# A change to a kernel

A Trainium2 kernel in raw Bass. Each change is traced through the code before it is run; then its result is given, and at the end why.

## The inputs

From the reference program:

~~~python
D_MODEL = 1024
BATCH = 1
SEQ = 256
DEPTH = 2
HEAD_DIM = 64
N_HEADS = D_MODEL // HEAD_DIM
D_FF = 4 * D_MODEL
N_MIXERS = 2
MOBA_BLOCK = 256
MOBA_TOPK = 3
MOBA_Q_CHUNK = 8
SB_Q_BLOCK = 128
REL_BUCKETS = 32
REL_MAX_DIST = 128
LN_EPS = 1e-5
DEEPNORM_ALPHA = (2.0 * DEPTH) ** 0.25
DEEPNORM_BETA = (8.0 * DEPTH) ** -0.25
kernel_name = "moba_stickbreaking_deepnorm_hybrid"
_drawn_inputs = setup_inputs
def setup_inputs(seed: int = 0) -> dict:
    key = jax.random.key(seed)
    ks = jax.random.split(key, 10)
    D = D_MODEL
    x = jax.random.normal(ks[0], (BATCH, SEQ, D), jnp.float32)
    rel_bias = 0.5 * jax.random.normal(ks[1], (REL_BUCKETS, N_HEADS), jnp.float32)
    col_scale = jnp.concatenate([jnp.ones((2 * D,), jnp.float32),
                                 jnp.full((D,), DEEPNORM_BETA, jnp.float32)])
    w_qkv = jax.random.normal(ks[2], (DEPTH, D, 3 * D), jnp.float32) * (D ** -0.5) * col_scale
    w_o = jax.random.normal(ks[3], (DEPTH, D, D), jnp.float32) * (D ** -0.5) * DEEPNORM_BETA
    ln_mix_g = 1.0 + 0.02 * jax.random.normal(ks[4], (DEPTH, D), jnp.float32)
    ln_mix_b = 0.02 * jax.random.normal(ks[5], (DEPTH, D), jnp.float32)
    w_up = jax.random.normal(ks[6], (DEPTH, D, D_FF), jnp.float32) * (D ** -0.5) * DEEPNORM_BETA
    w_down = jax.random.normal(ks[7], (DEPTH, D_FF, D), jnp.float32) * (D_FF ** -0.5) * DEEPNORM_BETA
    ln_ffn_g = 1.0 + 0.02 * jax.random.normal(ks[8], (DEPTH, D), jnp.float32)
    ln_ffn_b = 0.02 * jax.random.normal(ks[9], (DEPTH, D), jnp.float32)
    return {"x": x, "rel_bias": rel_bias, "w_qkv": w_qkv, "w_o": w_o,
            "ln_mix_g": ln_mix_g, "ln_mix_b": ln_mix_b, "w_up": w_up, "w_down": w_down,
            "ln_ffn_g": ln_ffn_g, "ln_ffn_b": ln_ffn_b}
def setup_inputs(seed=0):
    import zlib
    import numpy as np
    out = dict(_drawn_inputs(seed))
    spreads = {}
    factors = {'rel_bias': 3.674}
    for name, (base, spread) in spreads.items():
        noise = np.random.default_rng([zlib.crc32(name.encode()), seed]).standard_normal(out[name].shape)
        drawn = base * np.exp(spread * noise) if base else spread * noise
        out[name] = __import__('jax').numpy.asarray(drawn.astype(out[name].dtype))
    for name, factor in factors.items():
        out[name] = (out[name] * factor).astype(out[name].dtype)
    return out
~~~

## The kernel

This version passes the check below. Parts that the changes do not touch are left out, as marked.

~~~python
import math
from contextlib import ExitStack
import numpy as np
import concourse.bass as bass
from concourse import mybir
D = 1024
SEQ = 256
DEPTH = 2
HEADS = 16
DH = D // HEADS
FF = 4 * D
BUCKETS = 32
MAX_DIST = 128
EPS = 1e-5
ALPHA = (2.0 * DEPTH) ** 0.25
QK_SCALE = DH ** -0.5
BIG = 1.0e30
P = 128
TT = SEQ // P
KT = D // P
HG = 4
GROUPS = HEADS // HG
GC = HG * DH
FC = 256
CHUNKS = FF // FC
SLOTS = 4
UNIT = KT * GC
PROJ_UNITS = 3 * GROUPS
ATT_UNITS = PROJ_UNITS + GROUPS
LAYER_UNITS = ATT_UNITS + 2 * CHUNKS
TRIPS = (CHUNKS - 2) // 2
ACC = 0
PROJ = 2
UP = 4
UP0 = 0
SCORE = 4
PT = 6
OUT = 7
XT = 4
ROWS1 = slice(0, 256)
ROWS0 = slice(256, 384)
SW = 384
def bucket_starts():
    n = np.arange(SEQ)
    exact = BUCKETS // 2
    large = exact + (np.log(np.maximum(n, 1) / exact) / math.log(MAX_DIST / exact)
                     * (BUCKETS - exact)).astype(int)
    b = np.where(n < exact, n, np.minimum(large, BUCKETS - 1))
    return [int(np.argmax(b == i)) for i in range(BUCKETS)] + [SEQ]
def used_before_step(j):
    if j < HEADS - HG:
        return 3 + (3 * j) // HG
    return PROJ_UNITS + min(2, (j - (HEADS - HG)) // 2)
def split_plan():
    plan, done = [], 6
    for j in range(HEADS + 2):
        free = min(used_before_step(j) + SLOTS - 1, ATT_UNITS)
        plan.append(list(range(done, free)))
        done = max(done, free)
    assert done == ATT_UNITS
    return plan
def build(nc, x, rel_bias, w_qkv, w_o, ln_mix_g, ln_mix_b, w_up, w_down, ln_ffn_g, ln_ffn_b, out):
    F32, F32R = mybir.dt.float32, mybir.dt.float32r
    ACT = mybir.ActivationFunctionType
    ALU = mybir.AluOpType
    AX = mybir.AxisListType
    with ExitStack() as ctx:
        def sb(name, shape, dt=F32):
            return ctx.enter_context(nc.sbuf_tensor(name, shape, dt))
        def sem(name):
            return ctx.enter_context(nc.semaphore(name))
# ... lines 72 to 90 left out
        mask = sb("mask", [P, SW])
        ident = sb("ident", [P, P])
        relT = sb("relT", [HEADS, BUCKETS])
        by_dist = sb("by_dist", [HEADS, SW])
        gb_in = sb("gb_in", [8 * KT, P])
        gbT = sb("gbT", [P, 8 * KT])
        negmax = sb("negmax", [P, 2, 2])
        sums = sb("sums", [P, 2, 2])
        rinv = sb("rinv", [P, 2, 2])
        stats = sb("stats", [P, TT, 2, 6])
        mv = sb("mv", [P, TT, 2])
        veps = sb("veps", [P, TT])
        lnv = sb("lnv", [P, TT])
        rs0 = sb("rs0", [P, TT])
        nt = sb("nt", [P, TT, 2])
        rstd = sb("rstd", [P, TT])
        nmr = sb("nmr", [P, 1])
        ps = ctx.enter_context(nc.psum_tensor("ps", [P, 8, 512], F32))
        dist_dram = nc.dram_tensor("dist_dram", (HEADS, SW), F32, kind="Internal")
        bias = bias_rows[:, :].rearrange("p (h k) -> p h k", h=HEADS)
        gb_rows = bias_rows[:, :].rearrange("p (a d) -> p a d", a=4)
        raw_loaded = [sem(f"raw_loaded{s}") for s in range(SLOTS)]
        hi_done = sem("hi_done")
        lo_done = sem("lo_done")
        unit_used = sem("unit_used")
# ... lines 116 to 124 left out
        dve_own = sem("dve_own")
        act_own = sem("act_own")
        gbT_psum = sem("gbT_psum")
        gbT_ready = sem("gbT_ready")
        xhat0_ready = sem("xhat0_ready")
        xhat1_ready = sem("xhat1_ready")
        xT_psum = sem("xT_psum")
        xT0_hi = sem("xT0_hi")
        xT0_ready = sem("xT0_ready")
        xT32_ready = sem("xT32_ready")
        xT_ready = sem("xT_ready")
        h_ready = sem("h_ready")
        var_ready = sem("var_ready")
        rs0_ready = sem("rs0_ready")
        rstd_ready = sem("rstd_ready")
        piece_loaded = [sem(f"piece_loaded{q}") for q in range(4)]
        piece_hi = sem("piece_hi")
        piece_lo = sem("piece_lo")
        qkv_hi_ready = sem("qkv_hi_ready")
        qkv_ready = sem("qkv_ready")
        score_done = sem("score_done")
        z_ready = sem("z_ready")
        logit_ready = sem("logit_ready")
# ... lines 148 to 158 left out
        acc_done = sem("acc_done")
        y0_ready = sem("y0_ready")
        y1_ready = sem("y1_ready")
        def f32(ap):
            return ap.bitcast(F32)
        class Own:
            def __init__(self, s):
                self.s, self.n, self.shift = s, 0, 0
            def mark(self, ins):
                ins.then_inc(self.s, 1)
                self.n += 1
            def wait(self, eng):
                eng.wait_ge(self.s, self.n + self.shift)
        def uT(t, c):
            return t[:, c % 2, 0, :].rearrange("p (k s) -> p k s", k=FC // P)
        SPLITS = split_plan()
        A_STEPS = HEADS + 2
        block = ctx.enter_context(nc.Block())
        @block.sync
        def _(sp):
            for t in range(TT):
                sp.dma_start(h[:, t, :], x[0, t * P:(t + 1) * P, :]).then_inc(x_loaded[t], 16)
            first = w_qkv[0].rearrange("(q k p) n -> q p k n", p=P, q=4)
            for q in range(4):
                sp.dma_start(w_raw[:, 0, q * 512:(q + 1) * 512].rearrange("p (k n) -> p k n", k=2),
                             first[q, :, :, 0:GC]).then_inc(piece_loaded[q], 16)
            def load(n, slot, src, shape, always=False):
                if always or n >= SLOTS:
                    sp.wait_ge(lo_done, n - SLOTS + 1)
                dst = w_raw[:, slot, :].rearrange("p (k n) -> p k n", k=shape)
                sp.dma_start(dst, src).then_inc(raw_loaded[slot], 16)
            for l in range(DEPTH):
                n0 = l * LAYER_UNITS
                qkv_l = w_qkv[l].rearrange("(k p) (w n) -> p k w n", p=P, w=3)
                o_l = w_o[l].rearrange("(g k p) n -> p g k n", p=P, g=GROUPS)
                up_l = w_up[l].rearrange("(k p) n -> p k n", p=P)
                down_l = w_down[l].rearrange("(k p) n -> p k n", p=P)
                for m in range(1 if l == 0 else 0, PROJ_UNITS):
                    g, w = divmod(m, 3)
                    load(n0 + m, m % SLOTS, qkv_l[:, :, w, g * GC:(g + 1) * GC], KT)
                for g in range(GROUPS):
                    m = PROJ_UNITS + g
                    load(n0 + m, m % SLOTS, o_l[:, g], GC // P)
                def load_up(n, slot, c):
                    load(n, slot, up_l[:, :, bass.ds(c * FC, FC)], KT, True)
                def load_down(n, slot, c):
                    load(n, slot, down_l[:, bass.ds(c * (FC // P), FC // P), :], FC // P, True)
                f0 = n0 + ATT_UNITS
                load_up(f0, 0, 0)
                with sp.Fori(0, TRIPS) as i:
                    load_up(f0 + 1 + 4 * i, 1, 2 * i + 1)
                    load_down(f0 + 2 + 4 * i, 2, 2 * i)
                    load_up(f0 + 3 + 4 * i, 3, 2 * i + 2)
                    load_down(f0 + 4 + 4 * i, 0, 2 * i + 1)
                load_up(f0 + 29, 1, CHUNKS - 1)
                load_down(f0 + 30, 2, CHUNKS - 2)
                load_down(f0 + 31, 3, CHUNKS - 1)
            for q in range(2 * TT):
                t, s = divmod(q, 2)
                half = slice(s * 512, (s + 1) * 512)
                sp.wait_ge(y1_ready if t else y0_ready, s + 1)
                sp.dma_start(out[0, t * P:(t + 1) * P, half], h[:, t, half]).then_inc(out_stored, 16)
            sp.wait_ge(out_stored, 16 * 2 * TT)
        @block.gpsimd
        def _(pool):
            own = Own(pool_own)
            own.mark(pool.memset(ident[:, :], 0.0))
            own.mark(pool.memset(mask[:, :], 0.0))
            own.mark(pool.memset(by_dist[:, :], -BIG))
            pool.dma_start(relT[:, :], rel_bias.rearrange("b h -> h b"),
                           allow_slow_non_contiguous=True).then_inc(rel_loaded, 16)
            own.wait(pool)
            pool.affine_select(out=ident[:, :], in_=ident[:, :], compare_op=ALU.not_equal, fill=1.0,
                               base=0, pattern=[[-1, P]], channel_multiplier=1).then_inc(const_ready, 1)
            diag = mask[:, P:SW].rearrange("p (a k) -> p a k", a=2)
            pool.affine_select(out=diag, in_=diag, compare_op=ALU.is_gt, fill=-BIG,
                               base=0, pattern=[[0, 2], [-1, P]], channel_multiplier=1).then_inc(const_ready, 1)
            pool.wait_ge(rel_loaded, 16)
            starts = bucket_starts()
            exact = BUCKETS // 2
            own.mark(pool.tensor_copy(by_dist[:, P - 1:P - 1 + exact], relT[:, 0:exact]))
            for b in range(exact, BUCKETS):
                lo, hi = starts[b], starts[b + 1]
                own.mark(pool.tensor_copy(by_dist[:, P - 1 + lo:P - 1 + hi],
                                          relT[:, b:b + 1].to_broadcast([HEADS, hi - lo])))
            own.wait(pool)
            pool.dma_start(dist_dram.ap(), by_dist[:, :]).then_inc(dist_stored, 16)
            pool.wait_ge(dist_stored, 16)
            pool.dma_start(bias, bass.AP(dist_dram, 0, [[1, P], [SW, HEADS], [1, SEQ]])).then_inc(bias_loaded, 16)
            def split_lo(n, slot):
                pool.wait_ge(hi_done, n)
                pool.wait_ge(lo_done, n)
                pool.tensor_tensor(w_lo[:, slot, :], w_raw[:, slot, :], f32(w_hi[:, slot, :]),
                                   ALU.subtract).then_inc(lo_done, 1)
            for l in range(DEPTH):
                split_lo(l * LAYER_UNITS + ATT_UNITS, 0)
                split_lo(l * LAYER_UNITS + ATT_UNITS + 1, 1)
                if l == 0:
                    pool.wait_ge(z_ready, HEADS)
                else:
                    pool.wait_ge(h_ready, 2 * TT)
                for a, v in enumerate((ln_mix_g, ln_mix_b, ln_ffn_g, ln_ffn_b)):
                    pool.dma_start(gb_rows[:, a, :], bass.AP(v.tensor, l * D, [[0, P], [1, D]])).then_inc(rows_loaded, 16)
                pool.wait_ge(rows_loaded, 64 * (l + 1))
                for s in range(2):
                    ln = 2 * l + s + 1
                    if ln == 2 * DEPTH:
                        for c in range(2):
                            half = slice(c * 512, (c + 1) * 512)
                            pool.wait_ge(xhat0_ready, 2 * (ln - 1) + c + 1)
                            own.mark(pool.tensor_tensor(h[:, 0, half], h[:, 0, half], gb_rows[:, 2, half], ALU.mult))
                            own.wait(pool)
                            pool.tensor_tensor(h[:, 0, half], h[:, 0, half], gb_rows[:, 3, half],
                                               ALU.add).then_inc(y0_ready, 1)
                        break
                    if s == 1:
                        split_lo((l + 1) * LAYER_UNITS + 1, 1)
                    pool.wait_ge(xT_psum, 4 * (ln + 1))
                    for t in range(TT):
                        own.mark(pool.tensor_tensor(h[:, t, :], h[:, t, :], gb_rows[:, 2 * s, :], ALU.mult))
                        own.wait(pool)
                        pool.tensor_tensor(h[:, t, :], h[:, t, :], gb_rows[:, 2 * s + 1, :],
                                           ALU.add).then_inc(h_ready, 1)
        @block.scalar
        def _(act):
            own = Own(act_own)
            act.preload_act_table_set("natural_log_exp_and_others")
            for a, v in enumerate((ln_mix_g, ln_mix_b, ln_ffn_g, ln_ffn_b)):
                act.dma_start(gb_in[a * 2 * KT:(a + 1) * 2 * KT, :],
                              v.rearrange("l (k p) -> (l k) p", p=P)).then_inc(gb_loaded, 16)
            def split_hi(n, slot, always=False, uses=None):
                act.wait_ge(raw_loaded[slot], uses if uses is not None else 16 * (n // SLOTS + (slot > 0)))
                if always or n >= SLOTS:
                    act.wait_ge(unit_used, n - SLOTS + 1)
                act.copy(w_hi[:, slot, :], w_raw[:, slot, :]).then_inc(hi_done, 1)
            def split_piece(q):
                act.wait_ge(piece_loaded[q], 16)
                part = slice(q * 512, (q + 1) * 512)
                act.copy(w_hi[:, 0, part], w_raw[:, 0, part]).then_inc(piece_hi, 1)
            def xT_evac(ln):
                if ln == 0:
                    for q in range(KT // 2):
                        act.wait_ge(xT_psum, q + 1)
                        act.copy(xT_hi[:, 2 * q:2 * q + 2, :].rearrange("p k s -> p (k s)"),
                                 ps[:, XT + q, :]).then_inc(xT0_hi, 1)
                        split_piece(q)
                    return
                for k in range(KT):
                    if k % 2 == 0:
                        act.wait_ge(xT_psum, 4 * ln + k // 2 + 1)
                    if k >= 2 or ln >= 2:
                        act.wait_ge(xT_ready, 8 * (ln - 1) + k - 1)
                    src = ps[:, XT + k // 2, (k % 2) * SEQ:(k % 2 + 1) * SEQ]
                    if ln == 1 and k == 0:
                        act.wait_ge(gbT_ready, 1)
                    l, s = divmod(ln - 1, 2)
                    col = 4 * s * KT + l * KT + k
                    gain, offs = gbT[:, col:col + 1], gbT[:, col + 2 * KT:col + 2 * KT + 1]
                    act.activation(xT32[:, k % 2, :], src, ACT.Identity, bias=offs,
                                   scale=gain).then_inc(xT32_ready, 1)
            def ln_rstd(ln):
                for t in range(TT):
                    act.wait_ge(var_ready, TT * (ln - 1) + t + 1)
                    own.mark(act.activation(lnv[:, t:t + 1], veps[:, t:t + 1], ACT.Ln))
                    own.wait(act)
                    act.activation(rs0[:, t:t + 1], lnv[:, t:t + 1], ACT.Exp, scale=-0.5).then_inc(rs0_ready, 1)
                    if t == 0:
                        act.wait_ge(rstd_ready, ln)
                        for c in range(2):
                            half = h[:, 0, c * 512:(c + 1) * 512]
                            act.activation(half, half, ACT.Identity, bias=nmr[:, :],
                                           scale=rstd[:, 0:1]).then_inc(xhat0_ready, 1)
            def qkv_evac(l, g, w):
                m = 3 * g + w
                act.wait_ge(unit_used, LAYER_UNITS * l + m + 1)
                if g >= 2:
                    act.wait_ge(pv_done, HEADS * l + HG * (g - 1))
                act.activation(qkv_hi[:, g % 2, w, :], ps[:, PROJ + m % 2, :], ACT.Copy,
                               scale=QK_SCALE if w == 0 else 1.0).then_inc(qkv_hi_ready, 1)
            def exp_part(l, j):
                hd = HEADS * l + j
# ... lines 340 to 348 left out
                else:
                    act.activation(pj, zj, ACT.Exp).then_inc(exp_done, 1)
            def softplus_part(l, j):
                hd = HEADS * l + j
# ... lines 353 to 358 left out
                own.mark(act.activation(pj, zj, ACT.Abs))
                own.wait(act)
                own.mark(act.activation(pj, pj, ACT.Exp, scale=-1.0))
                own.wait(act)
                act.activation(pj, pj, ACT.Ln, bias=1.0).then_inc(soft_done, 1)
            def pT_evac(l, j):
                hd = HEADS * l + j
                act.wait_ge(pT_psum, hd + 1)
                if j >= 2:
                    act.wait_ge(pv_done, hd - 1)
                act.copy(pT_hi[:, j % 2, :], ps[:, PT, 0:SW]).then_inc(pT_hi_ready, 1)
            def o_evac(l, j):
                hd = HEADS * l + j
                rows = slice(DH * (j % 2), DH * (j % 2) + DH)
                act.wait_ge(pv_done, hd + 1)
                act.copy(oT_hi[rows, j // 2, :], ps[rows, OUT, 0:SEQ]).then_inc(oT_hi_ready, 1)
            def relu_evac(k, l, c, first=False):
                act.wait_ge(unit_used, LAYER_UNITS * l + ATT_UNITS + (1 if first else 2 * c))
                if not first:
                    act.wait_ge(uT_ready, CHUNKS * l + c)
                act.activation(relu[:, k, :], ps[:, UP0 if first else UP + k, :], ACT.Relu).then_inc(relu_ready, 1)
            xT_evac(0)
            for n in range(1, SLOTS):
                split_hi(n, n)
            for l in range(DEPTH):
                n0 = l * LAYER_UNITS
                qkv_evac(l, 0, 0)
                split_hi(n0 + 4, 0)
                qkv_evac(l, 0, 1)
                split_hi(n0 + 5, 1)
                qkv_evac(l, 0, 2)
                evac = 3
                for j in range(A_STEPS):
                    if l == 1 and j >= 2:
                        pT_evac(l, j - 2)
                    for m in SPLITS[j]:
                        split_hi(n0 + m, m % SLOTS)
# ... lines 396 to 443 left out
        def _(dve):
            own = Own(dve_own)
            def split_lo(n, slot):
                dve.wait_ge(hi_done, n)
                dve.tensor_tensor(w_lo[:, slot, :], w_raw[:, slot, :], f32(w_hi[:, slot, :]),
                                  ALU.subtract).then_inc(lo_done, 1)
            def split_piece(q):
                dve.wait_ge(piece_hi, q + 1)
                part = slice(q * 512, (q + 1) * 512)
                dve.tensor_tensor(w_lo[:, 0, part], w_raw[:, 0, part], f32(w_hi[:, 0, part]),
                                  ALU.subtract).then_inc(piece_lo if q < 3 else lo_done, 1)
            def xT_evac(ln):
                if ln == 0:
                    for q in range(KT // 2):
                        pair = [t[:, 2 * q:2 * q + 2, :].rearrange("p k s -> p (k s)") for t in (xT_hi, xT_lo)]
                        dve.wait_ge(xT0_hi, q + 1)
                        dve.tensor_tensor(pair[1], ps[:, XT + q, :], f32(pair[0]),
                                          ALU.subtract).then_inc(xT0_ready, 1)
                        split_piece(q)
                    return
                for k in range(KT):
                    dve.wait_ge(xT32_ready, 8 * (ln - 1) + k + 1)
                    own.mark(dve.tensor_copy(xT_hi[:, k, :], xT32[:, k % 2, :]))
                    own.wait(dve)
                    dve.tensor_tensor(xT_lo[:, k, :], xT32[:, k % 2, :], f32(xT_hi[:, k, :]),
                                      ALU.subtract).then_inc(xT_ready, 1)
            def norm(ln):
                def add(t, s):
                    hs = h[:, t, s * 512:(s + 1) * 512]
                    if t == 0 and s == 0 and ln >= 2:
                        dve.wait_ge(h_ready, TT * (ln - 1))
                    if 2 * t + s < 3:
                        dve.wait_ge(acc_done, 3 * (ln - 1) + 2 * t + s + 1)
                    else:
                        l, ffn = divmod(ln - 1, 2)
                        dve.wait_ge(unit_used, LAYER_UNITS * l + (LAYER_UNITS if ffn else ATT_UNITS))
                    own.mark(dve.scalar_tensor_tensor(hs, hs, ALPHA, ps[:, ACC + 2 * t + s, :],
                                                      ALU.mult, ALU.add))
                def measure(t, s):
                    own.wait(dve)
                    own.mark(dve.bn_stats(stats[:, t, s, :], h[:, t, s * 512:(s + 1) * 512]))
                def variance(t):
                    own.wait(dve)
                    own.mark(dve.bn_aggr(mv[:, t, :], stats[:, t, :, :]))
                    own.wait(dve)
                    dve.tensor_scalar(veps[:, t:t + 1], mv[:, t, 1:2], EPS, None,
                                      ALU.add).then_inc(var_ready, 1)
                def inverse_root(t):
                    dve.wait_ge(rs0_ready, TT * (ln - 1) + t + 1)
                    r0, v = rs0[:, t:t + 1], veps[:, t:t + 1]
                    own.mark(dve.scalar_tensor_tensor(nt[:, t, 0:1], r0, v, r0, ALU.mult, ALU.mult))
                    own.wait(dve)
                    own.mark(dve.scalar_tensor_tensor(nt[:, t, 1:2], nt[:, t, 0:1], 3.0, r0, ALU.subtract, ALU.mult))
                    own.wait(dve)
                    own.mark(dve.tensor_scalar(rstd[:, t:t + 1], nt[:, t, 1:2], -0.5, None, ALU.mult))
                    if t == 0:
                        dve.scalar_tensor_tensor(nmr[:, :], mv[:, 0, 0:1], 0.5, nt[:, 0, 1:2],
                                                 ALU.mult, ALU.mult).then_inc(rstd_ready, 1)
                def finish_tile1():
                    for s in range(2):
                        half = slice(s * 512, (s + 1) * 512)
                        row = h[:, 1, half]
                        if ln < 2 * DEPTH:
                            if s == 0:
                                inverse_root(1)
                                own.wait(dve)
                            dve.tensor_scalar(row, row, mv[:, 1, 0:1], rstd[:, 1:2],
                                              ALU.subtract, ALU.mult).then_inc(xhat1_ready, 1)
                        else:
                            own.mark(dve.scalar_tensor_tensor(row, row, mv[:, 1, 0:1], gb_rows[:, 2, half],
                                                              ALU.subtract, ALU.mult))
                            if s == 0:
                                inverse_root(1)
                            own.wait(dve)
                            dve.scalar_tensor_tensor(row, row, rstd[:, 1:2], gb_rows[:, 3, half],
                                                     ALU.mult, ALU.add).then_inc(y1_ready, 1)
                if ln == 2 * DEPTH:
                    dve.wait_ge(rows_loaded, 64 * DEPTH)
                add(0, 0)
                measure(0, 0)
                add(0, 1)
                measure(0, 1)
                variance(0)
                add(1, 0)
                inverse_root(0)
                measure(1, 0)
                add(1, 1)
                measure(1, 1)
                variance(1)
                finish_tile1()
            def qkv_evac(l, g, w):
                m = 3 * g + w
                dve.wait_ge(qkv_hi_ready, PROJ_UNITS * l + m + 1)
                dve.scalar_tensor_tensor(qkv_lo[:, g % 2, w, :], ps[:, PROJ + m % 2, :],
                                         QK_SCALE if w == 0 else 1.0, f32(qkv_hi[:, g % 2, w, :]),
                                         ALU.mult, ALU.subtract).then_inc(qkv_ready, 1)
            def scores(l, j):
                hd = HEADS * l + j
# ... lines 542 to 545 left out
                if l == 0:
# ... lines 547 to 551 left out
                    dve.scalar_tensor_tensor(zj[:, ROWS0], s[:, ROWS0], 1.0, rev0, ALU.mult,
                                             ALU.add).then_inc(z_ready, 1)
                    own.wait(dve)
                    dve.reduce_max(negmax[:, j % 2, 0:1], zj[:, ROWS1], AX.X, negate=True)
                    dve.wait_ge(z_ready, hd + 1)
                    dve.reduce_max(negmax[:, j % 2, 1:2], zj[:, ROWS0], AX.X, negate=True).then_inc(logit_ready, 1)
                else:
                    if j == 0:
                        dve.wait_ge(const_ready, 2)
                    dve.scalar_tensor_tensor(zj, s, 1.0, mask[:, :], ALU.mult, ALU.add).then_inc(z_ready, 1)
            def normalise(l, j):
                hd = HEADS * l + j
                dve.wait_ge(exp_done, hd + 1)
                own.mark(dve.reciprocal(rinv[:, j % 2, :], sums[:, j % 2, :]))
                own.wait(dve)
                for i, rows in enumerate((ROWS1, ROWS0)):
                    pj = p[:, j % 2, rows]
                    dve.tensor_scalar(pj, pj, rinv[:, j % 2, i:i + 1], None, ALU.mult).then_inc(prob_ready, 1)
            def stick(l, j):
                hd = HEADS * l + j
                zj, pj = z[:, j % 2, :], p[:, j % 2, :]
                dve.wait_ge(soft_done, j + 1)
                for rows in (ROWS1, ROWS0):
                    n = rows.stop - rows.start
                    back = bass.AP(p, (j % 2) * SW + rows.stop - 1, [[2 * SW, P], [-1, n]])
                    back_relu = bass.AP(relu, (j % 2) * 512 + rows.stop - 1, [[2 * 512, P], [-1, n]])
                    back_sum = bass.AP(cum, rows.stop - 1, [[SW, P], [-1, n]])
                    own.mark(dve.tensor_tensor_scan(back_sum, back_relu, back, 0.0, ALU.add, ALU.add))
                own.wait(dve)
                dve.tensor_tensor(zj, zj, cum[:, :], ALU.subtract).then_inc(logit_ready, 1)
            def pT_evac(l, j):
                hd = HEADS * l + j
                dve.wait_ge(pT_hi_ready, hd + 1)
                dve.tensor_tensor(pT_lo[:, j % 2, :], ps[:, PT, 0:SW], f32(pT_hi[:, j % 2, :]),
                                  ALU.subtract).then_inc(pT_ready, 1)
            def o_evac(l, j):
                hd = HEADS * l + j
                rows = slice(DH * (j % 2), DH * (j % 2) + DH)
                dve.wait_ge(oT_hi_ready, hd + 1)
                dve.tensor_tensor(oT_lo[rows, j // 2, :], ps[rows, OUT, 0:SEQ], f32(oT_hi[rows, j // 2, :]),
                                  ALU.subtract).then_inc(oT_ready, 1)
            def square(k, l, c):
                dve.wait_ge(relu_ready, CHUNKS * l + c + 1)
                own.mark(dve.tensor_tensor(u[:, :], relu[:, k, :], relu[:, k, :], ALU.mult))
                own.wait(dve)
                own.mark(dve.tensor_copy(qkv_hi[:, k, 0, :], u[:, :]))
                own.wait(dve)
                dve.tensor_tensor(qkv_lo[:, k, 0, :], u[:, :], f32(qkv_hi[:, k, 0, :]),
                                  ALU.subtract).then_inc(uT_ready, 1)
            xT_evac(0)
            for n in range(1, SLOTS):
                split_lo(n, n)
            dve.wait_ge(gbT_psum, 1)
            dve.tensor_copy(gbT[:, :], ps[:, OUT, 0:8 * KT]).then_inc(gbT_ready, 1)
            for l in range(DEPTH):
                n0 = l * LAYER_UNITS
                qkv_evac(l, 0, 0)
                split_lo(n0 + 4, 0)
                qkv_evac(l, 0, 1)
                split_lo(n0 + 5, 1)
                qkv_evac(l, 0, 2)
                evac = 3
                for j in range(A_STEPS):
                    if j < HEADS:
                        scores(l, j)
                    if l == 1:
                        if 1 <= j <= HEADS:
# ... lines 619 to 657 left out
                square(1, l, CHUNKS - 1)
                norm(2 * l + 2)
                if l + 1 < DEPTH:
                    xT_evac(2 * l + 2)
                    dve.wait_ge(lo_done, f0 + 34)
                    split_lo(f0 + 34, 2)
                    split_lo(f0 + 35, 3)
        @block.tensor
        def _(pe):
            PASSES = ((0, 0), (0, 1), (1, 0))
            xT, w, qkv, oT, pT = (xT_hi, xT_lo), (w_hi, w_lo), (qkv_hi, qkv_lo), (oT_hi, oT_lo), (pT_hi, pT_lo)
            def transposes(ln):
                for t in range(TT):
                    for k in range(KT):
                        if ln == 0 and k == 0:
                            pe.wait_ge(x_loaded[t], 16)
                        if ln >= 1 and k % 4 == 0:
                            pe.wait_ge(xhat1_ready if t else xhat0_ready, 2 * (ln - 1) + k // 4 + 1)
                        o = (k % 2) * SEQ + t * P
                        mm = pe.transpose(ps[:, XT + k // 2, o:o + P], h[:, t, k * P:(k + 1) * P], ident[:, :])
                        if t == TT - 1 and k % 2 == 1:
                            mm.then_inc(xT_psum, 1)
            def feature_major(slot, bank, k, ln):
                wk = [t[:, slot, :].rearrange("p (k n) -> p k n", k=KT) for t in w]
                if ln == 0:
# ... lines 683 to 691 left out
                return mm
            def token_major(slot, bank, k):
                wk = [t[:, slot, :].rearrange("p (k n) -> p k n", k=KT) for t in w]
                for t in range(TT):
                    for i, (a, b) in enumerate(PASSES):
                        mm = pe.matmul(ps[:, bank, t * GC:(t + 1) * GC], xT[a][:, k, t * P:(t + 1) * P],
                                       wk[b][:, k, :], start=(k == 0 and t == 0 and i == 0),
                                       stop=(k == KT - 1 and i == 2), skip_group_check=True)
                return mm
            def proj(l, m, k):
# ... lines 702 to 707 left out
                if k == 0:
                    if m >= 2:
                        pe.wait_ge(qkv_ready, PROJ_UNITS * l + m - 1)
                if which < 2:
                    mm = feature_major(m % SLOTS, PROJ + m % 2, k, 2 * l if m == 0 else None)
                else:
                    mm = token_major(m % SLOTS, PROJ + m % 2, k)
                if k == KT - 1:
                    mm.then_inc(unit_used, 1)
            def sum_part(slot, src, k_src, k, t, first, last, halves=(0, 1)):
                wk = [x[:, slot, :].rearrange("p (k n) -> p k n", k=FC // P) for x in w]
                for s in halves:
                    for i, (a, b) in enumerate(PASSES):
                        mm = pe.matmul(ps[:, ACC + 2 * t + s, :], src[a][:, k_src, t * P:(t + 1) * P],
                                       wk[b][:, k, s * 512:(s + 1) * 512],
                                       start=(first and i == 0), stop=(last and i == 2))
                return mm
            def o_slice(l, g, k, t, halves=(0, 1), last=False, used=False):
                pe.wait_ge(lo_done, l * LAYER_UNITS + PROJ_UNITS + g + 1)
                pe.wait_ge(oT_ready, HEADS * l + HG * g + 2 * (k + 1))
                if t == 1:
                    pe.wait_ge(qkv_ready, PROJ_UNITS * (l + 1))
                mm = sum_part((PROJ_UNITS + g) % SLOTS, oT, 2 * g + k, k, t, g == 0 and k == 0, last, halves)
                if used:
                    mm.then_inc(unit_used, 1)
                return mm
            def o_finish(l):
                o_slice(l, 2, 0, 1)
                for s in range(2):
                    o_slice(l, 3, 1, 0, (s,), last=True).then_inc(acc_done, 1)
                for s in range(2):
                    o_slice(l, 2, 1, 1, (s,), used=(s == 1))
                    o_slice(l, 3, 0, 1, (s,))
                    o_slice(l, 3, 1, 1, (s,), last=True).then_inc(unit_used if s else acc_done, 1)
            def last_units(units):
                for slot, src, k0, waits in units:
                    for which, count in waits:
                        pe.wait_ge(which, count)
                    final = slot == units[-1][0]
                    for s in range(2):
                        for k in range(2):
                            mm = sum_part(slot, src, k0 + k, k, 0, False, final and k == 1, halves=(s,))
                        if final:
                            mm.then_inc(acc_done, 1)
                for s in range(2):
                    for slot, src, k0, _ in units:
                        final = slot == units[-1][0]
                        for k in range(2):
                            mm = sum_part(slot, src, k0 + k, k, 1, False, final and k == 1, halves=(s,))
                        if s == 1:
                            mm.then_inc(unit_used, 1)
                    if s == 0:
                        mm.then_inc(acc_done, 1)
            def attend_scores(l, j):
                hd = HEADS * l + j
                par, tile, r0 = (j // HG) % 2, (j % HG) // 2, DH * (j % 2)
                if j % HG == 0:
                    pe.wait_ge(qkv_ready, PROJ_UNITS * l + 3 * (j // HG) + 2)
                if j >= 2:
                    pe.wait_ge(z_ready, hd - 1)
                q = [t[r0:r0 + DH, par, 0, tile * SEQ:(tile + 1) * SEQ] for t in qkv]
                kk = [t[r0:r0 + DH, par, 1, tile * SEQ:(tile + 1) * SEQ] for t in qkv]
                for cols, t, nk in ((ROWS1, 1, SEQ), (ROWS0, 0, P)):
                    for i, (a, b) in enumerate(PASSES):
                        mm = pe.matmul(ps[:, SCORE + j % 2, cols], q[a][:, t * P:(t + 1) * P], kk[b][:, 0:nk],
                                       start=(i == 0), stop=(i == 2))
                mm.then_inc(score_done, 1)
            def attend_transpose(l, j):
                hd = HEADS * l + j
                if l == 0:
                    pe.wait_ge(prob_ready, 2 * (j + 1))
                else:
                    pe.wait_ge(exp_done, hd + 1)
                if hd >= 1:
                    pe.wait_ge(pT_ready, hd)
                pj = p[:, j % 2, :]
                for dst, src in ((0, 256), (128, 0), (256, 128)):
                    mm = pe.transpose(ps[:, PT, dst:dst + P], pj[:, src:src + P], ident[:, :])
                mm.then_inc(pT_psum, 1)
            def attend_values(l, j):
                hd = HEADS * l + j
                par, pair = (j // HG) % 2, (j % HG) // 2
                pe.wait_ge(pT_ready, hd + 1)
                if j % HG == 0:
                    pe.wait_ge(qkv_ready, PROJ_UNITS * l + 3 * (j // HG) + 3)
                if hd >= 1:
                    pe.wait_ge(oT_ready, hd)
# ... lines 795 to 800 left out
            def up(l, c, n, slot, bank, ln=None, wait_bank=True):
                pe.wait_ge(lo_done, n + 1)
                if wait_bank:
                    pe.wait_ge(relu_ready, CHUNKS * l + c - 1)
                for k in range(KT):
                    mm = feature_major(slot, bank, k, ln)
                mm.then_inc(unit_used, 1)
            def down(l, c, n, slot, par, first=False):
                pe.wait_ge(lo_done, n + 1)
                pe.wait_ge(uT_ready, CHUNKS * l + c + 1)
                src = [uT(t, par) for t in qkv]
                for k in range(2):
                    for t in range(TT):
                        mm = sum_part(slot, src, k, k, t, first and k == 0, False)
                mm.then_inc(unit_used, 1)
# ... lines 816 to 829 left out
                    def fill():
                        if j < HEADS - HG:
                            for _ in range(2):
                                proj(l, *next(ksteps))
                        else:
                            part = next(slices, None)
                            if part is not None:
                                o_slice(l, *part, used=part[1:] == (1, 1))
# ... lines 838 to 877 left out
INS = ["x", "rel_bias", "w_qkv", "w_o", "ln_mix_g", "ln_mix_b", "w_up", "w_down", "ln_ffn_g", "ln_ffn_b"]
def kernel(**inputs):
# ... lines 880 to 885 left out
    for name in INS:
        a = _np.ascontiguousarray(inputs[name])
        arrays[f"in_{name}_dram"] = a
        args.append(nc.dram_tensor(f"in_{name}_dram", a.shape, _mybir.dt.from_np(a.dtype), kind="ExternalInput").ap())
    args.append(nc.dram_tensor("out_0_dram", (1, SEQ, D), _mybir.dt.float32, kind="ExternalOutput").ap())
# ... lines 891 to 894 left out
~~~

## The check

Each version is built for the chip and then run in the instruction-level simulator with its race detector on. The run must end, and the outputs must be finite and agree with the reference within bounds. A version can fail by a data race, a semaphore race, a deadlock, NaN or inf, wrong values, a read of memory that it has not written, or a refusal by the build. The simulator fills memory that was never written with NaN and refuses most reads of bytes that still belong to an earlier tile.

## Change 1, to the kernel above

~~~diff
--- before.py
+++ after.py
@@ -14,6 +14,9 @@
 EPS = 1e-5
 ALPHA = (2.0 * DEPTH) ** 0.25
 QK_SCALE = DH ** -0.5
+HALVES = [slice(c, c + 512) for c in (0, 512)]
+QUARTERS = [slice(c, c + 256) for c in range(0, D, 256)]
+ACC_PARTS = 4
 BIG = 1.0e30
 P = 128
 TT = SEQ // P
@@ -97,12 +100,13 @@
         negmax = sb("negmax", [P, 2, 2])
         sums = sb("sums", [P, 2, 2])
         rinv = sb("rinv", [P, 2, 2])
-        stats = sb("stats", [P, TT, 2, 6])
+        stats = sb("stats", [P, TT, 4, 6])
         mv = sb("mv", [P, TT, 2])
-        veps = sb("veps", [P, TT])
+        v4 = sb("v4", [P, TT])
         lnv = sb("lnv", [P, TT])
-        rs0 = sb("rs0", [P, TT])
-        nt = sb("nt", [P, TT, 2])
+        half_r0 = sb("half_r0", [P, TT])
+        newton = sb("newton", [P, TT])
+        norm_const = sb("norm_const", [P, 2])
         rstd = sb("rstd", [P, TT])
         nmr = sb("nmr", [P, 1])
         ps = ctx.enter_context(nc.psum_tensor("ps", [P, 8, 512], F32))
@@ -134,8 +138,9 @@
         xT32_ready = sem("xT32_ready")
         xT_ready = sem("xT_ready")
         h_ready = sem("h_ready")
+        norm_const_ready = sem("norm_const_ready")
         var_ready = sem("var_ready")
-        rs0_ready = sem("rs0_ready")
+        half_r0_ready = sem("half_r0_ready")
         rstd_ready = sem("rstd_ready")
         piece_loaded = [sem(f"piece_loaded{q}") for q in range(4)]
         piece_hi = sem("piece_hi")
@@ -222,6 +227,8 @@
         @block.gpsimd
         def _(pool):
             own = Own(pool_own)
+            pool.memset(norm_const[:, 0:1], EPS).then_inc(norm_const_ready, 1)
+            pool.memset(norm_const[:, 1:2], -math.log(2.0)).then_inc(norm_const_ready, 1)
             own.mark(pool.memset(ident[:, :], 0.0))
             own.mark(pool.memset(mask[:, :], 0.0))
             own.mark(pool.memset(by_dist[:, :], -BIG))
@@ -318,10 +325,13 @@
                                    scale=gain).then_inc(xT32_ready, 1)
             def ln_rstd(ln):
                 for t in range(TT):
+                    if ln == 1 and t == 0:
+                        act.wait_ge(norm_const_ready, 2)
                     act.wait_ge(var_ready, TT * (ln - 1) + t + 1)
-                    own.mark(act.activation(lnv[:, t:t + 1], veps[:, t:t + 1], ACT.Ln))
+                    own.mark(act.activation(lnv[:, t:t + 1], mv[:, t, 1:2], ACT.Ln, bias=norm_const[:, 0:1]))
                     own.wait(act)
-                    act.activation(rs0[:, t:t + 1], lnv[:, t:t + 1], ACT.Exp, scale=-0.5).then_inc(rs0_ready, 1)
+                    act.activation(half_r0[:, t:t + 1], lnv[:, t:t + 1], ACT.Exp, scale=-0.5,
+                                   bias=norm_const[:, 1:2]).then_inc(half_r0_ready, 1)
                     if t == 0:
                         act.wait_ge(rstd_ready, ln)
                         for c in range(2):
@@ -378,11 +388,13 @@
                     act.wait_ge(uT_ready, CHUNKS * l + c)
                 act.activation(relu[:, k, :], ps[:, UP0 if first else UP + k, :], ACT.Relu).then_inc(relu_ready, 1)
             xT_evac(0)
-            for n in range(1, SLOTS):
-                split_hi(n, n)
+            split_hi(1, 1)
+            split_hi(2, 2)
             for l in range(DEPTH):
                 n0 = l * LAYER_UNITS
                 qkv_evac(l, 0, 0)
+                if l == 0:
+                    split_hi(3, 3)
                 split_hi(n0 + 4, 0)
                 qkv_evac(l, 0, 1)
                 split_hi(n0 + 5, 1)
@@ -468,36 +480,36 @@
                     dve.tensor_tensor(xT_lo[:, k, :], xT32[:, k % 2, :], f32(xT_hi[:, k, :]),
                                       ALU.subtract).then_inc(xT_ready, 1)
             def norm(ln):
-                def add(t, s):
-                    hs = h[:, t, s * 512:(s + 1) * 512]
-                    if t == 0 and s == 0 and ln >= 2:
+                def add(t, cols, count):
+                    hs = h[:, t, cols]
+                    if count == 1 and ln >= 2:
                         dve.wait_ge(h_ready, TT * (ln - 1))
-                    if 2 * t + s < 3:
-                        dve.wait_ge(acc_done, 3 * (ln - 1) + 2 * t + s + 1)
+                    if count <= ACC_PARTS:
+                        dve.wait_ge(acc_done, ACC_PARTS * (ln - 1) + count)
                     else:
                         l, ffn = divmod(ln - 1, 2)
                         dve.wait_ge(unit_used, LAYER_UNITS * l + (LAYER_UNITS if ffn else ATT_UNITS))
-                    own.mark(dve.scalar_tensor_tensor(hs, hs, ALPHA, ps[:, ACC + 2 * t + s, :],
-                                                      ALU.mult, ALU.add))
-                def measure(t, s):
+                    bank = ps[:, ACC + 2 * t + cols.start // 512, cols.start % 512:(cols.stop - 1) % 512 + 1]
+                    own.mark(dve.scalar_tensor_tensor(hs, hs, ALPHA, bank, ALU.mult, ALU.add))
+                def measure(t, group, cols):
                     own.wait(dve)
-                    own.mark(dve.bn_stats(stats[:, t, s, :], h[:, t, s * 512:(s + 1) * 512]))
+                    own.mark(dve.bn_stats(stats[:, t, group, :], h[:, t, cols]))
                 def variance(t):
                     own.wait(dve)
-                    own.mark(dve.bn_aggr(mv[:, t, :], stats[:, t, :, :]))
+                    dve.bn_aggr(mv[:, t, :], stats[:, t, 0:2 * (t + 1), :]).then_inc(var_ready, 1)
+                    dve.wait_ge(var_ready, TT * (ln - 1) + t + 1)
+                    own.mark(dve.tensor_scalar(v4[:, t:t + 1], mv[:, t, 1:2], EPS, -4.0, ALU.add, ALU.mult))
+                def inverse_root(t):
+                    dve.wait_ge(half_r0_ready, TT * (ln - 1) + t + 1)
                     own.wait(dve)
-                    dve.tensor_scalar(veps[:, t:t + 1], mv[:, t, 1:2], EPS, None,
-                                      ALU.add).then_inc(var_ready, 1)
-                def inverse_root(t):
-                    dve.wait_ge(rs0_ready, TT * (ln - 1) + t + 1)
-                    r0, v = rs0[:, t:t + 1], veps[:, t:t + 1]
-                    own.mark(dve.scalar_tensor_tensor(nt[:, t, 0:1], r0, v, r0, ALU.mult, ALU.mult))
+                    r = half_r0[:, t:t + 1]
+                    own.mark(dve.scalar_tensor_tensor(newton[:, t:t + 1], r, v4[:, t:t + 1], r, ALU.mult, ALU.mult))
                     own.wait(dve)
-                    own.mark(dve.scalar_tensor_tensor(nt[:, t, 1:2], nt[:, t, 0:1], 3.0, r0, ALU.subtract, ALU.mult))
-                    own.wait(dve)
-                    own.mark(dve.tensor_scalar(rstd[:, t:t + 1], nt[:, t, 1:2], -0.5, None, ALU.mult))
+                    own.mark(dve.scalar_tensor_tensor(rstd[:, t:t + 1], newton[:, t:t + 1], 3.0, r,
+                                                      ALU.add, ALU.mult))
                     if t == 0:
-                        dve.scalar_tensor_tensor(nmr[:, :], mv[:, 0, 0:1], 0.5, nt[:, 0, 1:2],
+                        own.wait(dve)
+                        dve.scalar_tensor_tensor(nmr[:, :], mv[:, 0, 0:1], -1.0, rstd[:, 0:1],
                                                  ALU.mult, ALU.mult).then_inc(rstd_ready, 1)
                 def finish_tile1():
                     for s in range(2):
@@ -519,16 +531,17 @@
                                                      ALU.mult, ALU.add).then_inc(y1_ready, 1)
                 if ln == 2 * DEPTH:
                     dve.wait_ge(rows_loaded, 64 * DEPTH)
-                add(0, 0)
-                measure(0, 0)
-                add(0, 1)
-                measure(0, 1)
+                for i in range(2):
+                    add(0, HALVES[i], i + 1)
+                    measure(0, i, HALVES[i])
                 variance(0)
-                add(1, 0)
+                add(1, HALVES[0], 3)
                 inverse_root(0)
-                measure(1, 0)
-                add(1, 1)
-                measure(1, 1)
+                for i in range(2):
+                    measure(1, i, QUARTERS[i])
+                for i in (2, 3):
+                    add(1, QUARTERS[i], i + 2)
+                    measure(1, i, QUARTERS[i])
                 variance(1)
                 finish_tile1()
             def qkv_evac(l, g, w):
@@ -599,13 +612,15 @@
                 dve.tensor_tensor(qkv_lo[:, k, 0, :], u[:, :], f32(qkv_hi[:, k, 0, :]),
                                   ALU.subtract).then_inc(uT_ready, 1)
             xT_evac(0)
-            for n in range(1, SLOTS):
-                split_lo(n, n)
-            dve.wait_ge(gbT_psum, 1)
-            dve.tensor_copy(gbT[:, :], ps[:, OUT, 0:8 * KT]).then_inc(gbT_ready, 1)
+            split_lo(1, 1)
+            split_lo(2, 2)
             for l in range(DEPTH):
                 n0 = l * LAYER_UNITS
                 qkv_evac(l, 0, 0)
+                if l == 0:
+                    split_lo(3, 3)
+                    dve.wait_ge(gbT_psum, 1)
+                    dve.tensor_copy(gbT[:, :], ps[:, OUT, 0:8 * KT]).then_inc(gbT_ready, 1)
                 split_lo(n0 + 4, 0)
                 qkv_evac(l, 0, 1)
                 split_lo(n0 + 5, 1)
@@ -664,6 +679,7 @@
                     split_lo(f0 + 35, 3)
         @block.tensor
         def _(pe):
+            TILE1_PARTS = (HALVES[0], QUARTERS[2], QUARTERS[3])
             PASSES = ((0, 0), (0, 1), (1, 0))
             xT, w, qkv, oT, pT = (xT_hi, xT_lo), (w_hi, w_lo), (qkv_hi, qkv_lo), (oT_hi, oT_lo), (pT_hi, pT_lo)
             def transposes(ln):
@@ -714,49 +730,50 @@
                     mm = token_major(m % SLOTS, PROJ + m % 2, k)
                 if k == KT - 1:
                     mm.then_inc(unit_used, 1)
-            def sum_part(slot, src, k_src, k, t, first, last, halves=(0, 1)):
+            def sum_part(slot, src, k_src, k, t, first, last, parts=HALVES):
                 wk = [x[:, slot, :].rearrange("p (k n) -> p k n", k=FC // P) for x in w]
-                for s in halves:
+                for cols in parts:
+                    bank = ps[:, ACC + 2 * t + cols.start // 512, cols.start % 512:(cols.stop - 1) % 512 + 1]
                     for i, (a, b) in enumerate(PASSES):
-                        mm = pe.matmul(ps[:, ACC + 2 * t + s, :], src[a][:, k_src, t * P:(t + 1) * P],
-                                       wk[b][:, k, s * 512:(s + 1) * 512],
-                                       start=(first and i == 0), stop=(last and i == 2))
+                        mm = pe.matmul(bank, src[a][:, k_src, t * P:(t + 1) * P], wk[b][:, k, cols],
+                                       start=(first and i == 0), stop=(last and i == 2), skip_group_check=True)
                 return mm
-            def o_slice(l, g, k, t, halves=(0, 1), last=False, used=False):
+            def o_slice(l, g, k, t, parts=HALVES, last=False, used=False):
                 pe.wait_ge(lo_done, l * LAYER_UNITS + PROJ_UNITS + g + 1)
                 pe.wait_ge(oT_ready, HEADS * l + HG * g + 2 * (k + 1))
                 if t == 1:
                     pe.wait_ge(qkv_ready, PROJ_UNITS * (l + 1))
-                mm = sum_part((PROJ_UNITS + g) % SLOTS, oT, 2 * g + k, k, t, g == 0 and k == 0, last, halves)
+                mm = sum_part((PROJ_UNITS + g) % SLOTS, oT, 2 * g + k, k, t, g == 0 and k == 0, last, parts)
                 if used:
                     mm.then_inc(unit_used, 1)
                 return mm
             def o_finish(l):
                 o_slice(l, 2, 0, 1)
-                for s in range(2):
-                    o_slice(l, 3, 1, 0, (s,), last=True).then_inc(acc_done, 1)
-                for s in range(2):
-                    o_slice(l, 2, 1, 1, (s,), used=(s == 1))
-                    o_slice(l, 3, 0, 1, (s,))
-                    o_slice(l, 3, 1, 1, (s,), last=True).then_inc(unit_used if s else acc_done, 1)
+                for cols in HALVES:
+                    o_slice(l, 3, 1, 0, (cols,), last=True).then_inc(acc_done, 1)
+                for cols in TILE1_PARTS:
+                    final = cols.stop == D
+                    o_slice(l, 2, 1, 1, (cols,), used=final)
+                    o_slice(l, 3, 0, 1, (cols,))
+                    o_slice(l, 3, 1, 1, (cols,), last=True).then_inc(unit_used if final else acc_done, 1)
             def last_units(units):
                 for slot, src, k0, waits in units:
                     for which, count in waits:
                         pe.wait_ge(which, count)
                     final = slot == units[-1][0]
-                    for s in range(2):
+                    for cols in HALVES:
                         for k in range(2):
-                            mm = sum_part(slot, src, k0 + k, k, 0, False, final and k == 1, halves=(s,))
+                            mm = sum_part(slot, src, k0 + k, k, 0, False, final and k == 1, (cols,))
                         if final:
                             mm.then_inc(acc_done, 1)
-                for s in range(2):
+                for cols in TILE1_PARTS:
                     for slot, src, k0, _ in units:
                         final = slot == units[-1][0]
                         for k in range(2):
-                            mm = sum_part(slot, src, k0 + k, k, 1, False, final and k == 1, halves=(s,))
-                        if s == 1:
+                            mm = sum_part(slot, src, k0 + k, k, 1, False, final and k == 1, (cols,))
+                        if cols.stop == D:
                             mm.then_inc(unit_used, 1)
-                    if s == 0:
+                    if cols.stop < D:
                         mm.then_inc(acc_done, 1)
             def attend_scores(l, j):
                 hd = HEADS * l + j
~~~

### Trace

1. The hunks, in order.
- Constants: HALVES (two 512-column slices), QUARTERS (four 256-column slices), ACC_PARTS = 4.
- Buffers: stats grows to four groups per tile; veps, rs0 and nt become v4, half_r0 and newton; norm_const [P, 2] is new.
- Semaphores: norm_const_ready is new; rs0_ready becomes half_r0_ready.
- Pool: two memsets of norm_const.
- ACT ln_rstd: Ln reads mv with an EPS bias; Exp has a bias of -ln 2.
- ACT and DVE startup: unit 3's split moves behind qkv_evac(0, 0, 0), and so does the gbT copy.
- DVE norm: tile 1 is added as a half and two quarters; acc_done counts four per norm; the Newton step is rewritten.
- PE: sum_part takes column slices; o_finish and last_units finish tile 1 in TILE1_PARTS, banks ACC+2 and ACC+3.

2. norm_const. Two Pool memsets each add 1 to norm_const_ready, and ACT executes `act.wait_ge(norm_const_ready, 2)` before its first Ln. Could one column still be unwritten? No: there are exactly two increments and the wait needs both. No later writer touches the buffer. Growth is a few bytes per partition.

3. Startup. hi_done counts units 1, 2, 3, since unit 0 uses piece_hi. ACT now runs split 1, split 2, then waits `unit_used >= 1` in qkv_evac, then split 3. Does unit 0 need unit 3? Its last lo piece raises lo_done to 1; units 1 and 2 raise it to 2 and 3. Unit 0 is token-independent of slot 3, so qkv_evac(0,0,0) can run; DVE then waits hi_done 3 and raises lo_done to 4. The SP load of unit 4 needs lo_done 1. Unit 2's `qkv_ready >= 1` comes from DVE's first evacuation, ahead of split 3. No cycle appears in the printed lines; part of proj and the PE's gbT transpose are left out.

4. gbT. The copy out of bank OUT = 7 comes later. Can PE overwrite bank 7 first? attend_values(0, 0) waits `pT_ready >= 1`, incremented by DVE in pT_evac, behind the gbT copy in DVE's queue. The Trainium skill (PSUM page) calls that queue strict FIFO, and many DVE instructions, several with own waits, lie between. ACT's first gbT read waits gbT_ready, long afterwards. Closed, apart from the unseen part of attend_values.

5. Newton step. half_r0 = exp(-0.5·ln(v+eps) - ln 2) = r0/2. v4 = (v+eps)·(-4). newton = r·v4·r = -(v+eps)·r0². rstd = (newton + 3)·r = 0.5·r0·(3 - (v+eps)·r0²), the right formula. nmr = -mean·rstd, also right. Values are sound.

6. Ordering of those small buffers. bn_aggr increments var_ready, and DVE waits the same count: ln=1, t=0 gives 1; t=1 gives 2; ln=4, t=1 gives 8. ACT waits the same counts before reading mv. v4 is marked and inverse_root's own.wait covers it. The nmr instruction follows own.wait on rstd, so rstd_ready also carries rstd to ACT. Is mv rewritten under ACT's read? The next norm's bn_aggr follows DVE's half_r0_ready waits, and Exp follows the completed Ln. Closed.

7. Statistics. Tile 0 writes groups 0 and 1 and aggregates `0:2`; tile 1 writes groups 0..3 and aggregates `0:4`. Group sizes are equal inside each tile, 512 or 256. No unwritten group is read.

8. Counts. For each norm PE raises acc_done at tile 0 half 0 (1), half 1 (2), tile 1 half 0 (3), quarter 2 (4); quarter 3 goes to unit_used. DVE waits counts 1, 2, 3, then `i + 2` = 4 for quarter 2 and 5 > ACC_PARTS for quarter 3, which takes unit_used. At ln = 4 the base is 12 and the last value 16. These agree. In o_finish unit_used still receives two increments, both in the last part (`cols.stop == D`).

9. Bank slices. HALVES[1] gives bank 3 columns 0:512, since (1023 % 512)+1 = 512. QUARTERS[2] = 512:768 gives bank 3, 0:256. QUARTERS[3] = 768:1024 gives bank 3, 256:512. All in bounds. Start flags sit only on g = 0, k = 0 full halves (or on `first` in down), so no later clear of has_written hits the other quarter.

10. Who touches bank 3 when quarter 2 is announced? PE increments acc_done on quarter 2's last matmul and goes straight on to quarter 3. In o_finish that is o_slice(2,1,1), o_slice(3,0,1), o_slice(3,1,1) with QUARTERS[3]: nine matmuls writing bank 3, columns 256:512, all 128 partitions. DVE runs `add(1, QUARTERS[2], 4)` after only acc_done 4·(ln-1)+4, reading bank 3, columns 0:256, on the same partitions. PE waits for nothing from that add; the waits in o_slice are lo_done, oT_ready and qkv_ready, already met. DVE does not wait for unit_used until count 5. So a PE write and a DVE read of one bank are unordered.

11. Do disjoint columns save it? The Trainium skill's PSUM page says a TensorE write and a VectorE access collide per bank and 32-partition quadrant, disjoint columns included, and asks for semaphores by bank. So they do not. The older split used `s` = 0 in bank 2 and `s` = 1 in bank 3, with each bank announced after its last write, which kept that rule.

12. Can they coincide in time? In last_units quarter 3 has units × 2 × 3 matmuls of 256 columns, over 1 µs for two units or more at about 0.1 µs each. DVE has by then only the tile 1 half-0 add, the inverse root and two 256-column measures behind acc_done 3, roughly the length of PE's quarter 2. The add can therefore start while quarter 3 streams. In o_finish DVE arrives near the end of quarter 3, so overlap there is closer. The left-out call fixes the unit count, but the missing order does not depend on it.

13. Other bank pairs: tile 1 half 0 is bank 2 alone, and PE then writes only bank 3. Tile 0's halves are in banks 0 and 1 and finished when announced. These are clean.

14. Weighing: arithmetic, counts, startup and constants hold. The one fault is bank 3, read by DVE for quarter 2 while PE may still accumulate quarter 3, first met in norm(1) and again in each norm. If the check compares only bytes, the columns are disjoint and the version would pass; with bank conflicts counted it fails. The forecast is a PSUM bank conflict.

Verdict before the run: it fails with a data race (chance of passing: 35 in 100).

### Result

The version failed with a data race.

~~~text
PsumBankConflict: PSUM bank conflict (core 0): DVE READ(ps) and the earlier PE WRITE(ps) both use PSUM bank 3, partitions 0-31, and nothing orders them: the earlier instruction is PE instruction #938 and engine DVE is only synchronized with PE instructions through #929.
Prior Instruction I-3290 :  PE Matmult out=[dt.float32@ps_set+1792:[[4096, 128], [1, 256]]] in=[dt.float32r@w_hi_set+7936:[[8192, 128], [1, 256]], dt.float32r@oT_lo_set+1920:[[2048, 128], [1, 128]]] start_tensor_calc=False stop_tensor_calc=True tile_size=(128, 128) tile_position=(0, 0)  update:S[unit_used]++1
Current Instruction I-1533 : DVE TensorScalarPtr wait:S[acc_done]>=4 out=[dt.float32@h_set+1536:[[2048, 128], [1, 256]]] in=[dt.float32@h_set+1536:[[2048, 128], [1, 256]], 1.4142135623730951, dt.float32@ps_set+1536:[[4096, 128], [1, 256]]] op0=AluOpType.mult reverse0=False op1=AluOpType.add reverse1=False apply_transpose=False is_tensor_scalar_addr=False is_scalar_tensor_tensor=True is_tensor_tensor_scan=False negate_second_output=False  update:S[dve_own]++1
~~~

## Trying a fix

Steps 10 and 11 found it. In norm(1), `add(1, QUARTERS[2], 4)` reads ps+1536 after `acc_done` 4, synchronized through PE #929. PE #938, nine matmuls later, writes ps+1792 in bank 3. The quarter 2 read needs the final `unit_used`, posted after bank 3's last write.

~~~diff
--- before.py
+++ after.py
@@ -485,5 +485,5 @@
                     if count == 1 and ln >= 2:
                         dve.wait_ge(h_ready, TT * (ln - 1))
-                    if count <= ACC_PARTS:
+                    if count < ACC_PARTS:
                         dve.wait_ge(acc_done, ACC_PARTS * (ln - 1) + count)
                     else:
~~~

Count 4 now takes the `unit_used` branch, so both reads of bank 3 follow its last matmul, in all four norms. Counts 1 to 3 still announce finished banks. PE raises `acc_done` four times per norm, so the bases stay right, and no PE wait before that `unit_used` depends on this add. The remaining risk is a later fault hidden behind norm(1), in the new small buffers or left-out lines; their printed ordering appears closed. Chance of passing: 90 in 100.

The patched version passed the check.

The run confirms that ordering the quarter 2 add after the final `unit_used` clears the report and that no later fault was hidden behind norm(1); the patched version was not run on a chip. It cures the fault and adds no more order than bank 3 needs. It gives up the overlap of that add with quarter 3's matmuls; the quarter-wise adds and statistics stay. PE's fourth `acc_done` increment now only keeps the per-norm base right.

## Why change 1 failed

The deciding rule is the bank rule on the Trainium skill's PSUM page: a TensorE write and a VectorE access need an order between them when they share a bank and quadrant, whatever the columns. Before the change each tile 1 half had a bank of its own, announced after its last write. On a chip, by that page, accesses that overlap in time raise `PSUM_COLLISION` and can return wrong data. Whether they overlap here is timing (not run).

The trace in hindsight. The forecast was right. Steps 10 and 11 decided it, and both hold. The result settles step 14's doubt whether only bytes are compared: bank conflicts count. The overlap estimates in step 12 are guesses, with the unit count in left-out lines, and the report did not need them. Steps 3 and 4 rest partly on left-out lines of proj and attend_values. The patched version keeps the reordered startup, the rewritten Newton step and the statistics over quarters, and it passed, so none of them fails this check.

To carry over. When a change announces part of a PSUM accumulation earlier, check whether the producer still writes any column of that same bank and quadrant after the increment the reader waits for, without first waiting for the reader; disjoint columns do not separate the two engines.
